# A change to a kernel

A Trainium2 kernel in raw Bass. Each change is traced through the code before it is run; then its result is given, and at the end why.

## The inputs

From the reference program:

~~~python
D_MODEL = 2048
BATCH = 1
SEQ = 256
DEPTH = 1
MLA_HEADS = 16
MLA_QK_DIM = 128
MLA_V_DIM = 128
MLA_Q_RANK = 512
MLA_KV_RANK = 256
IDX_HEADS = 16
IDX_DIM = 64
IDX_TOPK_MAX = 256
Q_BLOCK = 128
GLA_HEADS = 4
GLA_KEY_DIM = D_MODEL // 2
GLA_VAL_DIM = D_MODEL
GLA_GATE_RANK = 16
GLA_GATE_TAU = 16.0
GLA_CHUNK = 64
FFN_HIDDEN = -(-8 * D_MODEL // (3 * 256)) * 256
N_MIXERS = 2
DEEPNORM_ALPHA = (2 * DEPTH) ** 0.25
DEEPNORM_BETA = (8 * DEPTH) ** -0.25
NORM_EPS = 1e-5
kernel_name = "hybrid_dsa_gla_deepnorm"
_drawn_inputs = setup_inputs
def setup_inputs(seed: int = 0) -> dict:
    key = jax.random.key(seed)
    ks = iter(jax.random.split(key, 64))
    def nrm(shape, scale):
        return jax.random.normal(next(ks), shape, jnp.float32) * scale
    def gain(n):
        return 1.0 + nrm((n,), 0.02)
    D, F = D_MODEL, FFN_HIDDEN
    beta = DEEPNORM_BETA
    inp = {"x": nrm((BATCH, SEQ, D), 1.0)}
    inp["l0_w_in"] = nrm((D, MLA_Q_RANK + MLA_KV_RANK + IDX_DIM + IDX_HEADS), D ** -0.5)
    inp["l0_q_norm"] = gain(MLA_Q_RANK)
    inp["l0_kv_norm"] = gain(MLA_KV_RANK)
    inp["l0_w_uq"] = nrm((MLA_Q_RANK, MLA_HEADS * MLA_QK_DIM), MLA_Q_RANK ** -0.5)
    inp["l0_w_qidx"] = nrm((MLA_Q_RANK, IDX_HEADS * IDX_DIM), MLA_Q_RANK ** -0.5)
    inp["l0_w_uk"] = nrm((MLA_HEADS, MLA_QK_DIM, MLA_KV_RANK), MLA_KV_RANK ** -0.5)
    inp["l0_w_uv"] = nrm((MLA_HEADS, MLA_KV_RANK, MLA_V_DIM), MLA_KV_RANK ** -0.5)
    inp["l0_w_out"] = nrm((MLA_HEADS * MLA_V_DIM, D), beta * (MLA_HEADS * MLA_V_DIM) ** -0.5)
    inp["l0_ln1_g"] = gain(D)
    inp["l0_ln1_b"] = nrm((D,), 0.02)
    inp["l0_ffn_gate"] = nrm((D, F), D ** -0.5)
    inp["l0_ffn_up"] = nrm((D, F), D ** -0.5)
    inp["l0_ffn_down"] = nrm((F, D), beta * F ** -0.5)
    inp["l0_ln2_g"] = gain(D)
    inp["l0_ln2_b"] = nrm((D,), 0.02)
    inp["l1_w_in"] = nrm((D, 2 * GLA_KEY_DIM + 2 * GLA_VAL_DIM + GLA_GATE_RANK), D ** -0.5)
    inp["l1_w_gk_up"] = nrm((GLA_GATE_RANK, GLA_KEY_DIM), GLA_GATE_RANK ** -0.5)
    inp["l1_b_gk"] = nrm((GLA_KEY_DIM,), 0.1)
    inp["l1_head_norm"] = gain(GLA_VAL_DIM // GLA_HEADS)
    inp["l1_w_out"] = nrm((GLA_VAL_DIM, D), beta * GLA_VAL_DIM ** -0.5)
    inp["l1_ln1_g"] = gain(D)
    inp["l1_ln1_b"] = nrm((D,), 0.02)
    inp["l1_ffn_gate"] = nrm((D, F), D ** -0.5)
    inp["l1_ffn_up"] = nrm((D, F), D ** -0.5)
    inp["l1_ffn_down"] = nrm((F, D), beta * F ** -0.5)
    inp["l1_ln2_g"] = gain(D)
    inp["l1_ln2_b"] = nrm((D,), 0.02)
    return inp
def setup_inputs(seed=0):
    import zlib
    import numpy as np
    out = dict(_drawn_inputs(seed))
    spreads = {}
    factors = {'l0_q_norm': 5.219,
     'l0_kv_norm': 8.0,
     'l0_ln1_g': 2.674,
     'l0_ln1_b': 2.734,
     'l0_ln2_g': 2.791,
     'l0_ln2_b': 2.75}
    for name, (base, spread) in spreads.items():
        noise = np.random.default_rng([zlib.crc32(name.encode()), seed]).standard_normal(out[name].shape)
        drawn = base * np.exp(spread * noise) if base else spread * noise
        out[name] = __import__('jax').numpy.asarray(drawn.astype(out[name].dtype))
    for name, factor in factors.items():
        out[name] = (out[name] * factor).astype(out[name].dtype)
    return out
~~~

## The kernel

This version passes the check below. Parts that the changes do not touch are left out, as marked.

~~~python
from contextlib import ExitStack
import numpy as np
import concourse.bass as bass
from concourse import mybir
F32 = mybir.dt.float32
F32R = mybir.dt.float32r
ACT = mybir.ActivationFunctionType
ALU = mybir.AluOpType
AX = mybir.AxisListType
P = 128
D = 2048
S = 256
TOK = S // P
KD = D // P
Q_RANK = 512
KV_RANK = 256
IDX_DIM = 64
IDX_HEADS = 16
# ... lines 19 to 22 left out
KF = FFN // P
ALPHA = 2.0 ** 0.25
EPS = 1e-5
ATTN_SCALE = HD ** -0.5
IDX_SCALE = (IDX_HEADS ** -0.5) * (IDX_DIM ** -0.5)
W_IN = Q_RANK + KV_RANK + IDX_DIM + IDX_HEADS
KQ = Q_RANK // P
KV = KV_RANK // P
GH = 4
GROUPS = HEADS // GH
KEYS = S + P
MASKED = 1e30
NOT_CAUSAL = -3.0e38
TAKEN = -3.4e38
NOT_TAKEN = -3.2e38
# ... lines 38 to 46 stand in the diff
R_DOWN = R_FFN + 2 * KF
POOL_NORM = HEADS - GH
PIECE_AT = (0, 2, 4, 5)
RELU = 3
CHUNKS = D // 512
GC = 512
COL_GROUPS = D // GC
OUT_K = HALF // GC
OUT_HALVES = KD // OUT_K
DOWN_K = (2, 1) * 4 + (2, 2) * 8
DOWN_BLOCKS = len(DOWN_K) // 2
DOWN_K0 = tuple(sum(DOWN_K[:h]) for h in range(len(DOWN_K)))
HELD = len(DOWN_K) - 2 * RING
M_QIDX = 0
M_GROUP = M_QIDX + IDX_HEADS * IDX_DIM // P
# ... lines 62 to 74 stand in the diff
        def sb(name, shape, dt=F32):
            return ctx.enter_context(nc.sbuf_tensor(name, shape, dt))
        def sem(name):
            return ctx.enter_context(nc.semaphore(name))
        raw = sb("raw", [P, RING, RAW_ELEMS])
        w_hi = sb("w_hi", [P, RING, HALF], F32R)
        w_lo = sb("w_lo", [P, RING, HALF], F32R)
        base_a = nc.sbuf_base
        act_t = sb("act_t", [P, KD, 2, S], F32R)
        base_r = nc.sbuf_base
# ... lines 85 to 87 left out
        low = sb("low", [P, 2, S])
# ... lines 89 to 93 left out
        def at(base):
            offset = [base]
            def place(name, shape, dt=F32):
                t = nc.alloc_sbuf_tensor_at(name, shape, dt, offset=offset[0])
                offset[0] += int(np.prod(shape[1:])) * 4
                return t
            return place
        place = at(base_a)
        q_t = place("q_t", [P, 2, GH, S])
        k_t = place("k_t", [P, 2, GH, S])
        v_n = place("v_n", [P, 2, TOK, GH * HD])
        score = place("score", [P, KEYS])
        work = place("work", [P, KEYS])
# ... lines 107 to 112 stand in the diff
        gu_hi = place("gu_hi", [P, RING, HALF], F32R)
        gu_lo = place("gu_lo", [P, RING, HALF], F32R)
        place = at(base_r)
        down_hi = place("down_hi", [P, RING, HALF], F32R)
# ... lines 117 to 132 stand in the diff
        ln2_rows = at(base_a)("ln2_rows", [P, 2, D])
        ssq = small[:, 0:4]
        rms_v = small[:, 4:8]
        rstd4 = small[:, 8:12]
        rms_r = small[:, 24:28]
# ... lines 138 to 141 left out
        table_in = sb("table_in", [P, 2])
        row_min = sb("row_min", [P, 2, TOK])
        row_sum = sb("row_sum", [P, 2, TOK])
        row_inv = sb("row_inv", [P, 2, TOK])
# ... lines 146 to 152 stand in the diff
        ln1_rows_full = sem("ln1_rows_full")
        ln2_rows_full = sem("ln2_rows_full")
        out_done = sem("out_done")
        hi_done = sem("hi_done")
        lo_done = sem("lo_done")
        pe_used = sem("pe_used")
        ident_done = sem("ident_done")
        ssq_done = sem("ssq_done")
        rms_var = sem("rms_var")
# ... lines 162 to 172 stand in the diff
        comb_done = sem("comb_done")
        logits_full = sem("logits_full")
# ... lines 175 to 207 left out
        ffn_hi = sem("ffn_hi")
        ffn_lo = sem("ffn_lo")
# ... lines 210 to 231 stand in the diff
                g, j = divmod(v - 2 * R_GROUP, 4)
                return acc_full, M_GROUP + g * M_PER_GROUP + (2, 4, 8, 10)[j]
# ... lines 234 to 259 stand in the diff
                r = R_GROUP + 2 * g
                load(r, r % RING, RAW_ELEMS, a["w_uq"][g])
                load(r + 1, (r + 1) % RING, RAW_ELEMS, a["w_ukv"][g])
                if g == 0:
                    sp.dma_start(xn[:], a["x"].rearrange("(t p) d -> p t d", p=P)).then_inc(xn_full, 16)
# ... lines 265 to 268 left out
            sp.wait_ge(pv_full, HEADS)
# ... lines 270 to 273 left out
            def load_down(g, b):
                k0, k1 = DOWN_K0[2 * b], DOWN_K0[2 * b] + DOWN_K[2 * b] + DOWN_K[2 * b + 1]
# ... lines 276 to 279 left out
            sp.wait_ge(ffn_full, KF)
# ... lines 281 to 289 left out
            for t in range(TOK):
                for c in range(CHUNKS):
                    sp.wait_ge(y_done, CHUNKS * t + c + 1)
                    store(t, c)
# ... lines 294 to 368 stand in the diff
                    act.wait_ge(score_step, 2 * (h - RELU + 1))
                act.activation(relu[:, h % RELU, :], tp[:, h % 4, 0:KEYS], ACT.Relu,
                               scale=IDX_SCALE).then_inc(relu_done, 1)
            def piece(s):
# ... lines 373 to 377 left out
                else:
                    for t in range(TOK):
                        m = m0 + 8 + t
                        act.wait_ge(acc_full, m + 1)
# ... lines 382 to 386 left out
            for s in range(HEADS + 4):
                if s >= 4:
                    act.wait_ge(pv_full, s - 3)
                    act.activation(o_t[:, s - 4, 0, :], tp[:, 3, 0:S], ACT.Copy).then_inc(o_hi, 1)
                if 3 <= s < HEADS + 3:
                    act.wait_ge(pt_full, s - 2)
                    act.activation(prob_t[:, (s - 3) % 2, :], tp[:, 2, 0:KEYS], ACT.Copy).then_inc(pt_done, 1)
                if s < HEADS:
                    for t in range(TOK):
                        act.wait_ge(min_done, 2 * s + t + 1)
                        cols = slice(0, P) if t == 0 else slice(P, KEYS)
                        act.activation(prob[:, s % 3, cols], neg_s[:, s % 2, cols], ACT.Exp, scale=-1.0,
                                       bias=row_min[:, s % 2, t:t + 1],
                                       accum_out=row_sum[:, s % 2, t:t + 1]).then_inc(exp_done, 1)
# ... lines 401 to 405 left out
            def hi_loop(used, raw_count, half, slot, n=HALF, first=None):
                first = half * n if first is None else first
                if half == 0:
                    act.wait_ge(raw_full[slot], 16 * raw_count)
                act.wait_ge(*used)
# ... lines 411 to 417 stand in the diff
            with act.Fori(1, COL_GROUPS - 1) as g:
                for h in range(OUT_HALVES):
# ... lines 420 to 426 stand in the diff
            for h in range(OUT_HALVES):
                r = R_OUT + RING * (COL_GROUPS - 1) + h // 2
# ... lines 429 to 434 left out
            def sqrt_step(t, n):
                act.wait_ge(var_done, n)
                act.activation(ln_s[:, t:t + 1], ln_v[:, t:t + 1], ACT.Sqrt).then_inc(sqrt_done, 1)
            def turned_hi(t, c):
                act.wait_ge(xt_full, CHUNKS * t + c + 1)
                src = tp[:, c, :].rearrange("p (k s) -> p k s", s=P)
                act.activation(act_t[:, 4 * c:4 * c + 4, 0, t * P:(t + 1) * P], src, ACT.Copy).then_inc(xt_hi, 1)
# ... lines 442 to 456 left out
            def ffn_low_step(tile, c):
                act.wait_ge(ffn_full, tile + 1)
                act.activation(low[:], acc[:, 2 * c:2 * c + 2, S:2 * S], ACT.Copy).then_inc(ffn_low, 1)
# ... lines 460 to 462 left out
            def ffn_hi_step(tile):
                act.wait_ge(ffn_hid, tile + 1)
                act.activation(hid_flat[:, bass.ds(tile * 2 * S, S)], hid[:], ACT.Copy).then_inc(ffn_hi, 1)
# ... lines 466 to 472 stand in the diff
                        ffn_hi_step(tile - 2)
                ffn_low_step(tile - 1, 1 - c)
# ... lines 475 to 477 left out
                ffn_tile(1, i)
            def down_half(h, g):
# ... lines 480 to 486 stand in the diff
                if h == 0:
                    ffn_silu_step(KF - 2)
# ... lines 489 to 496 left out
                    down_half(h, g)
            for h in range(HELD + RING):
# ... lines 499 to 506 stand in the diff
            load_table(ACT.Sqrt)
            sqrt_step(0, 3)
# ... lines 509 to 563 stand in the diff
                dve.wait_ge(relu_done, h + 1)
                for t, cols in blocks:
                    w_idx = proj[:, t, w0 + h:w0 + h + 1]
# ... lines 567 to 574 left out
            def piece(s):
# ... lines 576 to 583 left out
                else:
                    for t in range(TOK):
                        m = m0 + 2 * GH + t
                        dve.wait_ge(low_done, m + 1)
                        dve.tensor_copy(v_n[:, g % 2, t, S:2 * S], acc[:, m % 4, S:2 * S]).then_inc(comb_done, 1)
            dve.wait_ge(score_masked, 2)
            for n in range(TOPK // 8):
# ... lines 591 to 593 left out
                for t, cols in blocks:
                    dve.max(top8[:, t, :], src[:, cols]).then_inc(top_step, 1)
                for t, cols in blocks:
                    dve.wait_ge(top_step, 4 * n + t + 1)
                    dve.match_replace(work[:, cols], top8[:, t, :], src[:, cols], TAKEN).then_inc(top_step, 1)
# ... lines 599 to 773 left out
            residual(COL_GROUPS - 1, 1, M_DOWN, TOK * COL_GROUPS)
            row_stats(1, 4)
# ... lines 776 to 783 stand in the diff
                               pattern=[[-1, P]], channel_multiplier=1).then_inc(ident_done, 1)
            blocks = ((0, slice(0, P), P), (1, slice(P, KEYS), S))
            pool.wait_ge(score_step, 2 * IDX_HEADS)
            for t, cols, n in blocks:
                pool.affine_select(out=score[:, cols], in_=score[:, cols], compare_op=ALU.is_ge,
                                   fill=NOT_CAUSAL, base=t * P, pattern=[[-1, n]], channel_multiplier=1)\
                    .then_inc(score_masked, 1)
# ... lines 791 to 797 stand in the diff
                lo_pool(v)
# ... lines 799 to 804 left out
            for s in range(POOL_NORM):
                pool.wait_ge(inv_done, s + 1)
                for t, cols, n in blocks:
                    pool.tensor_scalar(prob[:, s % 3, cols], prob[:, s % 3, cols],
                                       row_inv[:, (s + 1) % 2, t:t + 1], None, ALU.mult).then_inc(prob_done, 1)
        @block.tensor
        def _(pe):
            def pair(bank, w, e0, rhs, start, stop):
                wh = w_hi[:, w, e0:e0 + P]
                wl = w_lo[:, w, e0:e0 + P]
                if start:
                    pe.matmul(acc[:, bank, :], wh, rhs, start=True, stop=False)
                    return pe.matmul(acc[:, bank, 0:S], wl, rhs[:, 0, :], start=False, stop=False,
# ... lines 818 to 867 stand in the diff
                pe.wait_ge(comb_done, h // 2 + 1)
# ... lines 869 to 871 left out
                for t, c0, n in ((0, 0, P), (1, P, S)):
                    last = pe.matmul(tp[:, h % 4, c0:c0 + n], qidx_t[rows, h // 2, t * P:(t + 1) * P],
                                     kidx_t[rows, 0:n], start=True, stop=True)
                last.then_inc(logits_full, 1)
            def piece(s):
# ... lines 877 to 879 left out
                if j < 2:
                    project(v, 2, KQ, cq_t, m0 + 2 * j)
# ... lines 882 to 888 stand in the diff
                        pe.wait_ge(comb_done, m - 3)
                        steps = [(k, x, wp) for k in range(KV) for x, wp in ((0, w_hi), (0, w_lo), (1, w_hi))]
                        for n, (k, x, wp) in enumerate(steps):
                            last = pe.matmul(acc[:, m % 4, :], ckv_t[:, k, x, t * P:(t + 1) * P],
                                             wp[:, w, k * 512:(k + 1) * 512], start=(n == 0),
                                             stop=(n == len(steps) - 1))
                        last.then_inc(acc_full, 1)
            for s in range(4):
                piece(s)
            pe.wait_ge(relu_done, IDX_HEADS)
            def product(bank0, t, lhs, k, parts, w, n, start, stop):
                for x, part in ((0, parts[0]), (0, parts[1]), (1, parts[0])):
                    last = pe.matmul(acc[:, bank0 + t, :], lhs[:, k, x, t * P:(t + 1) * P],
# ... lines 902 to 904 left out
            def wide(bank0, lhs, w, k_n, stop):
                def of(t, k, n):
                    return product(bank0, t, lhs, k, (w_hi, w_lo), w, n, k == 0, stop and (k, n) == k_n[-1])
                if stop:
                    for k, n in k_n:
                        last = of(0, k, n)
                    last.then_inc(acc_t0_full, 1)
                    for k, n in k_n:
                        last = of(1, k, n)
                    last.then_inc(acc_full, 1)
# ... lines 915 to 919 left out
            def out_k(ks, g):
                h = ks[0] // OUT_K
                if ks[0] == 0 and g <= 1:
                    pe.wait_ge(comb_done, M_OUT - 2 + 2 * g)
# ... lines 924 to 1058 left out
            def down_group(g):
                both = range(TOK)
                pe.wait_ge(res_done, TOK * (COL_GROUPS - 1 + g))
                pe.wait_ge(ffn_comb, KF - 1 + g % 2)
                held = HELD if g == COL_GROUPS - 1 else len(DOWN_K) - 1
                for h in range(held):
                    pe.wait_ge(lo_done, 2 * R_DOWN + len(DOWN_K) * g + h + 1)
                    if g == 0 and h == 0:
                        pe.wait_ge(ffn_lo, KF - 2)
                    down_half(g, h, both).then_inc(pe_used, 1)
                for t in both:
                    for h in range(held, len(DOWN_K)):
                        if t == 0:
                            pe.wait_ge(lo_done, 2 * R_DOWN + len(DOWN_K) * g + h + 1)
                        if g == 0:
                            pe.wait_ge(ffn_lo, KF)
                        last = down_half(g, h, (t,))
                    last.then_inc(*((acc_t0_full, 1) if t == 0 else (acc_full, 1)))
# ... lines 1077 to 1079 left out
def kernel(**inputs):
# ... lines 1081 to 1088 left out
    uk = w["l0_w_uk"].reshape(GROUPS, GH, HD, KV, P).transpose(0, 4, 1, 3, 2).reshape(GROUPS, P, -1)
    uv = w["l0_w_uv"].reshape(GROUPS, GH, KV, P, HD).transpose(0, 3, 2, 1, 4).reshape(GROUPS, P, -1)
# ... lines 1091 to 1098 stand in the diff
        "w_out": k_tiles(w["l0_w_out"], GC),
        "w_gu": np.stack([gate, up], axis=1).reshape(2 * KF, P, -1),
# ... lines 1101 to 1115 left out
~~~

## The check

Each version is built for the chip and then run in the instruction-level simulator with its race detector on. The run must end, and the outputs must be finite and agree with the reference within bounds. A version can fail by a data race, a semaphore race, a deadlock, NaN or inf, wrong values, a read of memory that it has not written, or a refusal by the build. The simulator fills memory that was never written with NaN and refuses most reads of bytes that still belong to an earlier tile. The race detector takes semaphore waits and drains, with what follows from them, as order. Queue order serves between TensorE's matmuls and transposes, except in the row-tile case below; on another engine it does not order a compute instruction's write after an earlier compute instruction's read, whatever the distance. It also counts as data races, when nothing orders them, two engines on one PSUM bank and 32-partition quadrant, reads included; two matmuls from different row tiles of one tiling mode into one bank and quadrant; and two Pool instructions in which different Q7 cores both read or both write the same 16 partitions, the cores being counted from each operand's start partition. A wait on an engine's compute instruction covers its earlier compute instructions. Most reads of SBUF or PSUM bytes last written under another tensor's name are refused, padding included.

## Change 1, to the kernel above

~~~diff
--- before.py
+++ after.py
@@ -38,9 +38,15 @@
 RAW_ELEMS = 2048
 HALF = RAW_ELEMS // 2
 RING = 4
-X_BLOCKS = (0, 2)
-IN_BLOCKS = (1, 3, 4, 5, 6, 7, 8, 9)
-R_QIDX = 10
+IN_COLS = S + W_IN
+IN_SLOTS = 7
+IN_RING = 3
+IN_HELD = 6
+IN_CUT = S + Q_RANK
+TWO_PARTS = 4
+IN_SPLITS = KD + TWO_PARTS
+WARM = 8
+R_QIDX = IN_SPLITS // 2
 R_GROUP = 12
 R_OUT = R_GROUP + 2 * GROUPS
 R_FFN = R_OUT + KD
@@ -62,13 +68,15 @@
 M_PER_GROUP = 2 * GH + TOK
 M_OUT = M_GROUP + GROUPS * M_PER_GROUP
 M_DOWN = M_OUT + COL_GROUPS
-USED_FFN = KD + (OUT_HALVES - 1) * COL_GROUPS
+USED_FFN = KD - 1 + (OUT_HALVES - 1) * COL_GROUPS
 USED_DOWN = USED_FFN + 3 * (KF - 1)
-SPLIT_ORDER = (0, 2, 3, 1)
-SPLIT_PLACE = {v: n for n, v in enumerate(SPLIT_ORDER)}
-def ring_index(v):
-    x_before = sum(1 for b in X_BLOCKS for h in (0, 1) if 2 * b + h < v)
-    return v - x_before
+AFTER_IN = {R_QIDX: IN_SPLITS - 3, R_QIDX + 1: IN_SPLITS - 2, R_QIDX + 2: IN_SPLITS, R_QIDX + 3: IN_SPLITS}
+def in_parts(k):
+    if k < TWO_PARTS:
+        return (2 * k, 0, IN_CUT), (2 * k + 1, IN_CUT, IN_COLS)
+    return ((k + TWO_PARTS, 0, IN_COLS),)
+def fills(r):
+    return (r - R_QIDX) // RING + 1
 def layer_kernel(nc, a):
     ctx = ExitStack()
     with ctx:
@@ -107,6 +115,12 @@
         key_bias = place("key_bias", [P, KEYS])
         top8 = place("top8", [P, TOK, 8])
         place = at(base_a)
+        in_hi = place("in_hi", [P, IN_RING, IN_COLS], F32R)
+        in_lo = place("in_lo", [P, IN_RING, IN_COLS], F32R)
+        place = at(base_r)
+        held_hi = place("held_hi", [P, IN_HELD, IN_COLS], F32R)
+        held_lo = place("held_lo", [P, IN_HELD, IN_COLS], F32R)
+        place = at(base_a)
         out_hi = place("out_hi", [P, RING, HALF], F32R)
         out_lo = place("out_lo", [P, RING, HALF], F32R)
         place = at(base_r + HEADS * 2 * S * 4)
@@ -117,16 +131,17 @@
         down_lo = place("down_lo", [P, RING, HALF], F32R)
         place = at(base_r)
         o_t = place("o_t", [P, HEADS, 2, S], F32R)
+        relu = place("relu", [P, RELU, KEYS])
+        neg_s = place("neg_s", [P, 2, KEYS])
+        prob = place("prob", [P, 3, KEYS])
+        prob_t = place("prob_t", [P, 2, KEYS])
+        place = at(base_r + 2 * IN_HELD * IN_COLS * 4)
         PROJ = Q_RANK + KV_RANK + 2 * IDX_DIM + IDX_HEADS
         proj = place("proj", [P, TOK, PROJ])
         cq_t = place("cq_t", [P, KQ, 2, S], F32R)
         ckv_t = place("ckv_t", [P, KV, 2, S], F32R)
         kidx_t = place("kidx_t", [P, S])
         qidx_t = place("qidx_t", [P, IDX_HEADS * IDX_DIM // P, S])
-        relu = place("relu", [P, RELU, KEYS])
-        neg_s = place("neg_s", [P, 2, KEYS])
-        prob = place("prob", [P, 3, KEYS])
-        prob_t = place("prob_t", [P, 2, KEYS])
         sq = place("sq", [P, Q_RANK])
         rms_g = place("rms_g", [P, KQ + KV])
         ln1_rows = at(base_r + (KF * 2 * S - 2 * D) * 4)("ln1_rows", [P, 2, D])
@@ -146,7 +161,9 @@
         acc = ctx.enter_context(nc.psum_tensor("acc", [P, 4, 512], F32))
         tp = ctx.enter_context(nc.psum_tensor("tp", [P, 4, 512], F32))
         raw_full = [sem(f"raw_full{i}") for i in range(RING)]
-        first_full = [sem(f"first_full{i}") for i in range(2)]
+        in_first = sem("in_first")
+        in_full = [sem(f"in_full{i}") for i in range(IN_SLOTS)]
+        warm_set = sem("warm_set")
         table_set = sem("table_set")
         rms_full = sem("rms_full")
         xn_full = sem("xn_full")
@@ -162,11 +179,13 @@
         rms_sqrt = sem("rms_sqrt")
         rms_inv = sem("rms_inv")
         proj_done = sem("proj_done")
-        proj_q_done = sem("proj_q_done")
+        proj_q0_done = sem("proj_q0_done")
+        proj_q1_done = sem("proj_q1_done")
         proj_t = sem("proj_t")
         c_hi = sem("c_hi")
         c_lo = sem("c_lo")
-        in_t0_full = sem("in_t0_full")
+        in_q_full = sem("in_q_full")
+        in_kv_full = sem("in_kv_full")
         acc_full = sem("acc_full")
         acc_t0_full = sem("acc_t0_full")
         low_done = sem("low_done")
@@ -210,22 +229,21 @@
         y_scaled = sem("y_scaled")
         y_done = sem("y_done")
         block = ctx.enter_context(nc.Block())
-        in_raw = {b: n for n, b in enumerate(IN_BLOCKS)}
+        raw_in = raw[:].rearrange("p r e -> p (r e)")[:, 0:IN_SLOTS * IN_COLS]\
+            .rearrange("p (n e) -> p n e", e=IN_COLS)
         hid_flat = hid_t[:].rearrange("p k h s -> p (k h s)")
         def flat(name):
             return a[name].rearrange("n p e -> (n p) e")
         w_out_rows, w_gu_rows, w_down_rows = flat("w_out"), flat("w_gu"), flat("w_down")
         def used_out(g, h):
             n = OUT_HALVES - 1
-            return (pe_used, KD + n * g + h + 1) if h < n else (acc_full, M_OUT + g + 1)
+            return (pe_used, KD - 1 + n * g + h + 1) if h < n else (acc_full, M_OUT + g + 1)
         def used_ffn(tile, j):
             return (pe_used, USED_FFN + 3 * (tile - 1) + j + 1) if j < 3 else (ffn_full, tile + 1)
         def used_down(g, h):
             n = len(DOWN_K) - 1
             return (pe_used, USED_DOWN + n * g + h + 1) if h < n else (acc_full, M_DOWN + g + 1)
         def used_static(v):
-            if v < 2 * R_QIDX:
-                return pe_used, sum(1 for b in IN_BLOCKS for h in (0, 1) if 2 * b + h <= v)
             if v < 2 * R_GROUP:
                 return acc_full, 2 * (v - 2 * R_QIDX) + 2
             if v < 2 * R_OUT:
@@ -234,26 +252,19 @@
             return used_out(*divmod(v - 2 * R_OUT, OUT_HALVES))
         @block.sync
         def _(sp):
-            def load(r, slot, dst_elems, src, first=False):
-                if not first:
-                    sp.wait_ge(lo_done, len(SPLIT_ORDER) if isinstance(r, int) and r == 4 else 2 * r - 6)
+            def load(r, slot, dst_elems, src):
+                sp.wait_ge(lo_done, AFTER_IN.get(r, 2 * r - 6) if isinstance(r, int) else 2 * r - 6)
                 sp.dma_start(raw[:, slot, 0:dst_elems], src).then_inc(raw_full[slot], 16)
-            for v in SPLIT_ORDER:
-                r, half = divmod(v, 2)
-                src = a["x_t"][0] if r in X_BLOCKS else a["w_in"][0]
-                n = HALF if r in X_BLOCKS else W_IN
-                full = raw_full[r] if half == 1 else first_full[r]
-                sp.dma_start(raw[:, r, half * n:(half + 1) * n], src[:, half * n:(half + 1) * n])\
-                    .then_inc(full, 16)
+            sp.dma_start(raw_in[:, 0, 0:IN_CUT], a["x_w"][0][:, 0:IN_CUT]).then_inc(in_first, 16)
+            sp.dma_start(raw_in[:, 0, IN_CUT:IN_COLS], a["x_w"][0][:, IN_CUT:IN_COLS]).then_inc(in_full[0], 16)
+            for k in range(1, KD):
+                if k >= IN_SLOTS:
+                    sp.wait_ge(lo_done, in_parts(k - IN_SLOTS)[-1][0] + 1)
+                sp.dma_start(raw_in[:, k % IN_SLOTS, :], a["x_w"][k]).then_inc(in_full[k % IN_SLOTS], 16)
             def rows(dst, first, full):
                 for n in range(2):
                     row = a["ln_rows"][first + n:first + n + 1, :].broadcast_to([P, D])
                     sp.dma_start(dst[:, n, :], row).then_inc(full, 16)
-            for r in range(len(SPLIT_ORDER) // 2, R_QIDX):
-                if r in X_BLOCKS:
-                    load(r, r % RING, RAW_ELEMS, a["x_t"][X_BLOCKS.index(r)], first=r < RING)
-                else:
-                    load(r, r % RING, 2 * W_IN, a["w_in"][in_raw[r]], first=r < RING)
             for n in range(2):
                 load(R_QIDX + n, (R_QIDX + n) % RING, RAW_ELEMS, a["w_qidx"][n])
             for g in range(GROUPS):
@@ -294,75 +305,90 @@
             sp.wait_ge(out_done, 16 * 8)
         @block.scalar
         def _(act):
+            def load_table(func):
+                act.activation(table_in[:, 1:2], table_in[:, 0:1], func)
             act.wait_ge(table_set, 1)
+            load_table(ACT.Sqrt)
+            def hi_in(k):
+                slot = k % IN_SLOTS
+                for v, c0, c1 in in_parts(k):
+                    if v == 0:
+                        act.wait_ge(in_first, 16)
+                    else:
+                        act.wait_ge(in_full[slot], 16 * (k // IN_SLOTS + 1))
+                    if k < KD - IN_HELD:
+                        if k >= IN_RING:
+                            act.wait_ge(pe_used, k - IN_RING + 1)
+                        dst = in_hi[:, k % IN_RING, c0:c1]
+                    else:
+                        dst = held_hi[:, k - KD + IN_HELD, c0:c1]
+                    act.activation(dst, raw_in[:, slot, c0:c1], ACT.Copy).then_inc(hi_done, 1)
             def hi_static(v):
                 r, half = divmod(v, 2)
-                if v in SPLIT_ORDER:
-                    act.wait_ge(raw_full[r] if half == 1 else first_full[r], 16)
-                elif half == 0:
-                    act.wait_ge(raw_full[r % RING], 16 * (r // RING + 1))
-                if r in X_BLOCKS:
-                    k0 = 8 * X_BLOCKS.index(r) + 4 * half
-                    src = raw[:, r % RING, half * HALF:(half + 1) * HALF].rearrange("p (k s) -> p k s", s=S)
-                    act.activation(act_t[:, k0:k0 + 4, 0, :], src, ACT.Copy).then_inc(hi_done, 1)
-                    return
-                w = ring_index(v)
-                if w >= RING:
-                    prev = next(u for u in range(v) if ring_index(u) == w - RING and u // 2 not in X_BLOCKS)
-                    act.wait_ge(*used_static(prev))
-                n = W_IN if r < R_QIDX else HALF
-                act.activation(w_hi[:, w % RING, 0:n], raw[:, r % RING, half * n:(half + 1) * n],
+                if half == 0:
+                    act.wait_ge(raw_full[r % RING], 16 * fills(r))
+                if v >= 2 * R_QIDX + RING:
+                    act.wait_ge(*used_static(v - RING))
+                act.activation(w_hi[:, v % RING, :], raw[:, r % RING, half * HALF:(half + 1) * HALF],
                                ACT.Copy).then_inc(hi_done, 1)
             def take_low(m):
                 act.wait_ge(acc_full, m + 1)
                 if m >= 2:
                     act.wait_ge(comb_done, m - 1)
                 act.activation(low[:, m % 2, :], acc[:, m % 4, S:2 * S], ACT.Copy).then_inc(low_done, 1)
-            def load_table(func):
-                act.activation(table_in[:, 1:2], table_in[:, 0:1], func)
-            for v in SPLIT_ORDER + tuple(range(len(SPLIT_ORDER), 2 * R_QIDX)):
-                hi_static(v)
-            hi_static(2 * R_QIDX)
-            hi_static(2 * R_QIDX + 1)
-            load_table(ACT.Sqrt)
+            for k in range(KD):
+                hi_in(k)
+            for half in range(4):
+                hi_static(2 * R_QIDX + half)
+            def square(n, src, width):
+                if n > 0:
+                    act.wait_ge(ssq_done, n)
+                act.activation(sq[:, 0:width], src, ACT.Square,
+                               accum_out=ssq[:, n:n + 1]).then_inc(ssq_done, 1)
+            c_kv, c_idx = Q_RANK, Q_RANK + KV_RANK
+            c_end = c_idx + 2 * IDX_DIM + IDX_HEADS
+            def take_kv(t):
+                act.wait_ge(in_kv_full, t + 1)
+                act.activation(proj[:, t, c_kv:c_idx + IDX_DIM], acc[:, 2 * t + 1, 0:KV_RANK + IDX_DIM],
+                               ACT.Copy).then_inc(proj_done, 1)
+                act.activation(proj[:, t, c_idx + IDX_DIM:c_end], acc[:, 2 * t + 1, KV_RANK:W_IN - Q_RANK],
+                               ACT.Copy).then_inc(proj_done, 1)
+                act.wait_ge(proj_done, 2 * t + 1)
+                square(TOK + t, proj[:, t, c_kv:c_idx], KV_RANK)
             for t in range(TOK):
-                if t == 0:
-                    act.wait_ge(in_t0_full, 1)
-                else:
-                    act.wait_ge(pe_used, KD)
-                act.activation(sq[:, 0:Q_RANK], acc[:, 2 * t, :], ACT.Square,
-                               accum_out=ssq[:, 2 * t:2 * t + 1]).then_inc(ssq_done, 1)
-                act.wait_ge(ssq_done, 2 * t + 1)
-                act.activation(sq[:, 0:KV_RANK], acc[:, 2 * t + 1, 0:KV_RANK], ACT.Square,
-                               accum_out=ssq[:, 2 * t + 1:2 * t + 2]).then_inc(ssq_done, 1)
-                act.wait_ge(ssq_done, 2 * t + 2)
-            act.wait_ge(rms_var, 2)
-            act.activation(rms_v, rstd4, ACT.Sqrt).then_inc(rms_sqrt, 1)
-            for t in range(TOK):
-                c = Q_RANK + KV_RANK
-                act.activation(proj[:, t, c:c + IDX_DIM], acc[:, 2 * t + 1, KV_RANK:KV_RANK + IDX_DIM],
-                               ACT.Copy).then_inc(proj_done, 1)
-                act.activation(proj[:, t, c + IDX_DIM:c + 2 * IDX_DIM + IDX_HEADS],
-                               acc[:, 2 * t + 1, KV_RANK:KV_RANK + IDX_DIM + IDX_HEADS],
-                               ACT.Copy).then_inc(proj_done, 1)
+                act.wait_ge(in_q_full, t + 1)
+                square(t, acc[:, 2 * t, :], Q_RANK)
+            act.wait_ge(rms_var, 1)
+            act.activation(rms_v[:, 0:TOK], rstd4[:, 0:TOK], ACT.Sqrt).then_inc(rms_sqrt, 1)
             act.wait_ge(rms_inv, 4)
-            for t in range(TOK):
-                act.activation(proj[:, t, Q_RANK:Q_RANK + KV_RANK], acc[:, 2 * t + 1, 0:KV_RANK], ACT.Copy,
-                               scale=rstd4[:, 2 * t + 1:2 * t + 2]).then_inc(proj_done, 1)
+            act.activation(proj[:, 0, 0:Q_RANK], acc[:, 0, :], ACT.Copy,
+                           scale=rstd4[:, 0:1]).then_inc(proj_q0_done, 1)
+            take_kv(0)
             act.wait_ge(rms_full, 16)
-            for n in range(KQ + KV):
+            def c_hi_step(n):
                 act.wait_ge(proj_t, (n | 1) + 1)
                 dst = cq_t[:, n, 0, :] if n < KQ else ckv_t[:, n - KQ, 0, :]
                 act.activation(dst, tp[:, n // 2, (n % 2) * S:(n % 2 + 1) * S], ACT.Copy,
                                scale=rms_g[:, n:n + 1]).then_inc(c_hi, 1)
-            act.wait_ge(proj_t, KQ + KV + 1)
-            act.activation(kidx_t[:], tp[:, 3, 0:S], ACT.Copy).then_inc(c_hi, 1)
-            hi_static(2 * R_QIDX + 2)
-            hi_static(2 * R_QIDX + 3)
-            for m in range(M_GROUP):
+            for n in range(KQ):
+                c_hi_step(n)
+            take_kv(1)
+            act.wait_ge(rms_var, 2)
+            act.activation(rms_v[:, TOK:2 * TOK], rstd4[:, TOK:2 * TOK], ACT.Sqrt).then_inc(rms_sqrt, 1)
+            take_low(0)
+            act.wait_ge(rms_inv, 8)
+            for t in range(TOK):
+                act.activation(proj[:, t, c_kv:c_idx], proj[:, t, c_kv:c_idx], ACT.Copy,
+                               scale=rstd4[:, TOK + t:TOK + t + 1]).then_inc(proj_done, 1)
+            for m in range(1, M_GROUP):
                 take_low(m)
                 if m % 2 == 1:
                     hi_static(2 * R_GROUP + m // 2)
+                if m == 4:
+                    for n in range(KQ, KQ + KV):
+                        c_hi_step(n)
+                    act.wait_ge(proj_t, KQ + KV + 1)
+                    act.activation(kidx_t[:], tp[:, 3, 0:S], ACT.Copy).then_inc(c_hi, 1)
             for h in range(IDX_HEADS):
                 act.wait_ge(logits_full, h + 1)
                 if h >= RELU:
@@ -411,7 +437,7 @@
                 act.activation(w_hi[:, (2 * slot + half) % RING, 0:n], raw[:, slot, first:first + n],
                                ACT.Copy).then_inc(hi_done, 1)
             def out_half(h, g):
-                hi_loop(used_out(g, h - 4) if h >= 4 else used_out(g - 1, h + 4), R_OUT // RING + 1 + g,
+                hi_loop(used_out(g, h - 4) if h >= 4 else used_out(g - 1, h + 4), fills(R_OUT + h // 2) + g,
                         h % 2, h // 2)
             out_half(6, 0)
             out_half(7, 0)
@@ -420,7 +446,7 @@
                     out_half(h, g)
             def hi_static_to(dst, used, r, half):
                 if half == 0:
-                    act.wait_ge(raw_full[r % RING], 16 * (r // RING + 1))
+                    act.wait_ge(raw_full[r % RING], 16 * fills(r))
                 if used is not None:
                     act.wait_ge(*used)
                 act.activation(dst, raw[:, r % RING, half * HALF:(half + 1) * HALF], ACT.Copy).then_inc(hi_done, 1)
@@ -466,7 +492,7 @@
             def ffn_tile(c, i):
                 tile = 2 * i + c
                 for j in range(4):
-                    hi_loop(used_ffn(tile - 1, j), R_FFN // RING + 1 + i, j % 2, 2 * c + j // 2)
+                    hi_loop(used_ffn(tile - 1, j), fills(R_FFN + 2 * c + j // 2) + i, j % 2, 2 * c + j // 2)
                     if j == 0:
                         ffn_silu_step(tile - 2)
                     if j == 1:
@@ -480,7 +506,7 @@
                 n = len(DOWN_K)
                 used = used_down(g, h - 4) if h >= 4 else \
                     used_ffn(KF - 1, h) if isinstance(g, int) and g == 0 else used_down(g - 1, h + n - 4)
-                hi_loop(used, R_DOWN // RING + 1 + DOWN_BLOCKS // RING * g + h // 8, h % 2, h // 2 % RING,
+                hi_loop(used, fills(R_DOWN + h // 2) + DOWN_BLOCKS // RING * g, h % 2, h // 2 % RING,
                         n=DOWN_K[h] * GC, first=h % 2 * HALF)
             for h in range(len(DOWN_K)):
                 down_half(h, 0)
@@ -499,8 +525,8 @@
                 down_half(h, COL_GROUPS - 1)
             for h in range(HELD + RING, len(DOWN_K)):
                 if h % 2 == 0:
-                    act.wait_ge(raw_full[h // 2 % RING], 16 * (R_DOWN // RING + 1 + DOWN_BLOCKS // RING *
-                                                               (COL_GROUPS - 1) + h // 8))
+                    act.wait_ge(raw_full[h // 2 % RING],
+                                16 * fills(R_DOWN + DOWN_BLOCKS * (COL_GROUPS - 1) + h // 2))
                 act.activation(down_hi[:, h - HELD - RING, 0:DOWN_K[h] * GC],
                                raw[:, h // 2 % RING, h % 2 * HALF:h % 2 * HALF + DOWN_K[h] * GC],
                                ACT.Copy).then_inc(hi_done, 1)
@@ -509,55 +535,64 @@
             sqrt_step(1, 4)
         @block.vector
         def _(dve):
+            dve.memset(low[:], 0.0).then_inc(warm_set, 1)
+            def lo_in(k):
+                for v, c0, c1 in in_parts(k):
+                    dve.wait_ge(hi_done, v + 1)
+                    if k < KD - IN_HELD:
+                        hi_, lo_ = in_hi[:, k % IN_RING, c0:c1], in_lo[:, k % IN_RING, c0:c1]
+                    else:
+                        n = k - KD + IN_HELD
+                        hi_, lo_ = held_hi[:, n, c0:c1], held_lo[:, n, c0:c1]
+                    dve.tensor_tensor(lo_, raw_in[:, k % IN_SLOTS, c0:c1], hi_, ALU.subtract).then_inc(lo_done, 1)
             def lo_static(v):
                 r, half = divmod(v, 2)
-                dve.wait_ge(hi_done, SPLIT_PLACE.get(v, v) + 1)
-                if r in X_BLOCKS:
-                    k0 = 8 * X_BLOCKS.index(r) + 4 * half
-                    src = raw[:, r % RING, half * HALF:(half + 1) * HALF].rearrange("p (k s) -> p k s", s=S)
-                    dve.tensor_tensor(act_t[:, k0:k0 + 4, 1, :], src, act_t[:, k0:k0 + 4, 0, :],
-                                      ALU.subtract).then_inc(lo_done, 1)
-                    return
-                w = ring_index(v)
-                n = W_IN if r < R_QIDX else HALF
-                dve.tensor_tensor(w_lo[:, w % RING, 0:n], raw[:, r % RING, half * n:(half + 1) * n],
-                                  w_hi[:, w % RING, 0:n], ALU.subtract).then_inc(lo_done, 1)
+                dve.wait_ge(hi_done, v + 1)
+                dve.tensor_tensor(w_lo[:, v % RING, :], raw[:, r % RING, half * HALF:(half + 1) * HALF],
+                                  w_hi[:, v % RING, :], ALU.subtract).then_inc(lo_done, 1)
             def combine(m, dst):
                 dve.wait_ge(low_done, m + 1)
                 dve.tensor_tensor(dst, acc[:, m % 4, 0:S], low[:, m % 2, :], ALU.add).then_inc(comb_done, 1)
-            for v in SPLIT_ORDER + tuple(range(len(SPLIT_ORDER), 2 * R_QIDX + 2)):
-                lo_static(v)
-            dve.wait_ge(ssq_done, 4)
-            for n, width in enumerate((Q_RANK, KV_RANK)):
-                dve.tensor_scalar(rstd4[:, n:4:2], ssq[:, n:4:2], 1.0 / width, EPS, ALU.mult, ALU.add)\
-                   .then_inc(rms_var, 1)
-            dve.wait_ge(rms_sqrt, 1)
-            dve.reciprocal(rms_r, rms_v).then_inc(rms_inv, 1)
-            dve.wait_ge(rms_inv, 1)
-            dve.tensor_tensor(rms_v, rms_r, rms_r, ALU.mult).then_inc(rms_inv, 1)
-            dve.wait_ge(rms_inv, 2)
-            dve.scalar_tensor_tensor(out=rms_v, in0=rms_v, scalar=-0.5, in1=rstd4, op0=ALU.mult,
-                                     op1=ALU.mult).then_inc(rms_inv, 1)
-            dve.wait_ge(rms_inv, 3)
-            dve.scalar_tensor_tensor(out=rstd4, in0=rms_v, scalar=1.5, in1=rms_r, op0=ALU.add,
-                                     op1=ALU.mult).then_inc(rms_inv, 1)
-            dve.wait_ge(rms_inv, 4)
-            for t in range(TOK):
-                dve.tensor_scalar(proj[:, t, 0:Q_RANK], acc[:, 2 * t, :], rstd4[:, 2 * t:2 * t + 1], None,
-                                  ALU.mult).then_inc(proj_q_done, 1)
-            for n in range(KQ + KV):
-                dve.wait_ge(c_hi, (n | 1) + 1)
+            for k in range(KD):
+                lo_in(k)
+            for half in range(4):
+                lo_static(2 * R_QIDX + half)
+            def rms_chain(n, width):
+                cols = slice(TOK * n, TOK * n + TOK)
+                mean, root, inv = rstd4[:, cols], rms_v[:, cols], rms_r[:, cols]
+                dve.wait_ge(ssq_done, TOK * n + TOK)
+                dve.tensor_scalar(mean, ssq[:, cols], 1.0 / width, EPS, ALU.mult, ALU.add).then_inc(rms_var, 1)
+                dve.wait_ge(rms_sqrt, n + 1)
+                dve.reciprocal(inv, root).then_inc(rms_inv, 1)
+                dve.wait_ge(rms_inv, 4 * n + 1)
+                dve.tensor_tensor(root, inv, inv, ALU.mult).then_inc(rms_inv, 1)
+                dve.wait_ge(rms_inv, 4 * n + 2)
+                dve.scalar_tensor_tensor(out=root, in0=root, scalar=-0.5, in1=mean, op0=ALU.mult,
+                                         op1=ALU.mult).then_inc(rms_inv, 1)
+                dve.wait_ge(rms_inv, 4 * n + 3)
+                dve.scalar_tensor_tensor(out=mean, in0=root, scalar=1.5, in1=inv, op0=ALU.add,
+                                         op1=ALU.mult).then_inc(rms_inv, 1)
+                dve.wait_ge(rms_inv, 4 * n + 4)
+            def c_lo_step(n):
+                dve.wait_ge(c_hi, n + 1)
                 hi_, lo_ = (cq_t[:, n, 0, :], cq_t[:, n, 1, :]) if n < KQ else \
                     (ckv_t[:, n - KQ, 0, :], ckv_t[:, n - KQ, 1, :])
                 dve.scalar_tensor_tensor(out=lo_, in0=tp[:, n // 2, (n % 2) * S:(n % 2 + 1) * S],
                                          scalar=rms_g[:, n:n + 1], in1=hi_, op0=ALU.mult,
                                          op1=ALU.subtract).then_inc(c_lo, 1)
-            lo_static(2 * R_QIDX + 2)
-            lo_static(2 * R_QIDX + 3)
+            rms_chain(0, Q_RANK)
+            dve.tensor_scalar(proj[:, 1, 0:Q_RANK], acc[:, 2, :], rstd4[:, 1:2], None,
+                              ALU.mult).then_inc(proj_q1_done, 1)
+            for n in range(KQ):
+                c_lo_step(n)
+            rms_chain(1, KV_RANK)
             for m in range(M_GROUP):
                 combine(m, qidx_t[:, m, :])
                 if m % 2 == 1:
                     lo_static(2 * R_GROUP + m // 2)
+                if m == 4:
+                    for n in range(KQ, KQ + KV):
+                        c_lo_step(n)
             w0 = Q_RANK + KV_RANK + 2 * IDX_DIM
             blocks = ((0, slice(0, P)), (1, slice(P, KEYS)))
             for h in range(IDX_HEADS):
@@ -776,8 +811,8 @@
             normalize(1, ln2_rows, y_scaled, y_done)
         @block.gpsimd
         def _(pool):
+            pool.memset(table_in[:], 1.0).then_inc(table_set, 1)
             pool.dma_start(rms_g[:], a["rms_g_t"]).then_inc(rms_full, 16)
-            pool.memset(table_in[:], 1.0).then_inc(table_set, 1)
             pool.memset(ident[:], 0.0).then_inc(ident_done, 1)
             pool.wait_ge(ident_done, 1)
             pool.affine_select(out=ident[:], in_=ident[:], compare_op=ALU.not_equal, fill=1.0, base=0,
@@ -791,7 +826,7 @@
             def lo_pool(v):
                 pool.wait_ge(hi_done, v + 1)
                 pool.wait_ge(lo_done, v)
-                w = ring_index(v) % RING
+                w = v % RING
                 pool.tensor_tensor(w_lo[:, w, :], raw[:, v // 2 % RING, v % 2 * HALF:(v % 2 + 1) * HALF],
                                    w_hi[:, w, :], ALU.subtract).then_inc(lo_done, 1)
             for v in range(2 * R_GROUP + 4, 2 * R_GROUP + 7):
@@ -818,50 +853,79 @@
                                      skip_group_check=True)
                 pe.matmul(acc[:, bank, 0:S], wl, rhs[:, 0, :], start=False, stop=False, skip_group_check=True)
                 return pe.matmul(acc[:, bank, :], wh, rhs, start=False, stop=stop)
-            spans = ((0, 0, Q_RANK), (1, Q_RANK, W_IN))
-            steps = [(k, t) for k in range(KD - 2) for t in range(TOK)]
-            steps += [(k, t) for t in range(TOK) for k in (KD - 2, KD - 1)]
-            for k, t in steps:
-                v = 2 * IN_BLOCKS[k // 2] + k % 2
-                w = ring_index(v) % RING
-                pe.wait_ge(lo_done, SPLIT_PLACE.get(v, v) + 1)
-                if k == 4 and t == 0:
-                    pe.wait_ge(lo_done, len(SPLIT_ORDER))
-                for x_part, w_part in ((0, w_hi), (0, w_lo), (1, w_hi)):
-                    for b, c0, c1 in spans:
-                        last = pe.matmul(acc[:, 2 * t + b, 0:c1 - c0],
-                                         act_t[:, k, x_part, t * P:(t + 1) * P], w_part[:, w, c0:c1],
-                                         start=(k == 0 and x_part == 0 and w_part is w_hi),
-                                         stop=(k == KD - 1 and x_part == 1))
-                if t == TOK - 1:
-                    last.then_inc(pe_used, 1)
-                elif k == KD - 1:
-                    last.then_inc(in_t0_full, 1)
-            pe.wait_ge(ident_done, 2)
+            pe.wait_ge(warm_set, 1)
+            for _ in range(WARM):
+                pe.matmul(tp[:, 0, 0:S], low[:, 0, 0:P], low[:, 1, :], start=True, stop=True)
+            def in_product(k, t, b):
+                c0, c1 = ((S, IN_CUT), (IN_CUT, IN_COLS))[b]
+                tok = slice(t * P, (t + 1) * P)
+                if k < KD - IN_HELD:
+                    hi_, lo_ = in_hi[:, k % IN_RING, :], in_lo[:, k % IN_RING, :]
+                else:
+                    hi_, lo_ = held_hi[:, k - KD + IN_HELD, :], held_lo[:, k - KD + IN_HELD, :]
+                for x, w in ((hi_, hi_), (hi_, lo_), (lo_, hi_)):
+                    last = pe.matmul(acc[:, 2 * t + b, 0:c1 - c0], x[:, tok], w[:, c0:c1],
+                                     start=(k == 0 and x is hi_ and w is hi_), stop=(k == KD - 1 and x is lo_))
+                return last
+            def in_wait(k, part):
+                parts = in_parts(k)
+                if part < len(parts):
+                    pe.wait_ge(lo_done, parts[part][0] + 1)
+            first_held = KD - IN_HELD
+            for k in range(first_held):
+                for b in range(2):
+                    in_wait(k, b)
+                    for t in range(TOK):
+                        last = in_product(k, t, b)
+                last.then_inc(pe_used, 1)
+            early = IN_HELD // 2
+            for k in range(first_held, first_held + early):
+                in_wait(k, 0)
+                for t in range(TOK):
+                    in_product(k, t, 0)
             for t in range(TOK):
-                for n in range(KQ + KV + 1):
-                    if n == 0:
-                        pe.wait_ge(proj_q_done, t + 1)
-                    if n == KQ:
-                        pe.wait_ge(proj_done, 2 * TOK + t + 1)
+                for k in range(first_held + early, KD):
+                    if t == 0:
+                        in_wait(k, 0)
+                    last = in_product(k, t, 0)
+                last.then_inc(in_q_full, 1)
+            def turn(t, tiles):
+                for n in tiles:
                     last = pe.transpose(tp[:, n // 2, (n % 2) * S + t * P:(n % 2) * S + (t + 1) * P],
                                         proj[:, t, n * P:(n + 1) * P], ident[:])
                     if t == TOK - 1:
                         last.then_inc(proj_t, 1)
+            for k in range(first_held, KD):
+                last = in_product(k, 0, 1)
+            last.then_inc(in_kv_full, 1)
+            pe.wait_ge(ident_done, 2)
+            pe.wait_ge(proj_q0_done, 1)
+            turn(0, range(KQ))
+            for k in range(first_held, KD):
+                last = in_product(k, 1, 1)
+                last.then_inc(*((pe_used, 1) if k < KD - 1 else (in_kv_full, 1)))
+            pe.wait_ge(proj_q1_done, 1)
+            turn(1, range(KQ))
             def project(v, tiles, kts, act_tiles, m0):
-                w = ring_index(v) % RING
+                w = v % RING
                 pe.wait_ge(lo_done, v + 1)
                 for n in range(tiles):
                     m = m0 + n
                     if m >= 4:
                         pe.wait_ge(comb_done, m - 3)
+                    elif m % 2 == 1:
+                        pe.wait_ge(proj_done, m + 1)
                     for k in range(kts):
+                        if m == 0:
+                            pe.wait_ge(c_lo, k + 1)
                         last = pair(m % 4, w, (n * kts + k) * P, act_tiles[:, k, :, :], k == 0, k == kts - 1)
                     last.then_inc(acc_full, 1)
-            pe.wait_ge(proj_done, 3 * TOK)
-            pe.wait_ge(c_lo, KQ)
             for half in range(4):
                 project(2 * R_QIDX + half, 2, KQ, cq_t, M_QIDX + 2 * half)
+                if half == 1:
+                    pe.wait_ge(proj_done, 3 * TOK)
+                    for t in range(TOK):
+                        turn(t, range(KQ, KQ + KV + 1))
             pe.wait_ge(c_hi, KQ + KV + 1)
             pe.wait_ge(c_lo, KQ + KV)
             for h in range(IDX_HEADS):
@@ -882,7 +946,7 @@
                 elif j == 2:
                     project(v, GH, KV, ckv_t, m0 + GH)
                 else:
-                    w = ring_index(v) % RING
+                    w = v % RING
                     pe.wait_ge(lo_done, v + 1)
                     for t in range(TOK):
                         m = m0 + 2 * GH + t
@@ -1091,8 +1155,7 @@
     gate, up = (k_tiles(w[n], P) for n in ("l0_ffn_gate", "l0_ffn_up"))
     arrays = {
         "x": x,
-        "x_t": x.T.reshape(2, 8, P, S).transpose(0, 2, 1, 3).reshape(2, P, -1),
-        "w_in": w["l0_w_in"].reshape(8, 2, P, W_IN).transpose(0, 2, 1, 3).reshape(8, P, -1),
+        "x_w": np.concatenate([x.T.reshape(KD, P, S), w["l0_w_in"].reshape(KD, P, W_IN)], axis=2),
         "w_qidx": k_tiles(w["l0_w_qidx"], P).reshape(2, 4, P, -1).transpose(0, 2, 1, 3).reshape(2, P, -1),
         "w_uq": uq,
         "w_ukv": np.concatenate([uk, uv], axis=2),
~~~

### Trace

1. The hunks, in order.
- Constants: `IN_COLS` = 256 + 848 = 1104, `IN_CUT` = 768, `IN_SPLITS` = 20, `R_QIDX` = 10, `USED_FFN` one lower, `AFTER_IN` = {10:17, 11:18, 12:20, 13:20}, `in_parts`, `fills`.
- New SBUF aliases `in_hi`/`in_lo` at `base_a`, `held_hi`/`held_lo` at `base_r`; `proj` and its followers moved behind them.
- New semaphores `in_first`, `in_full[7]`, `warm_set`, `proj_q0_done`, `proj_q1_done`, `in_q_full`, `in_kv_full`; view `raw_in`; `used_out` base 15.
- SP: 17 loads into `raw_in`.
- ACT: `hi_in`, `square`, `take_kv`, `c_hi_step`, a reordered norm phase; `fills` in all `raw_full` waits.
- DVE: memset of `low`, `lo_in`, `rms_chain`, `c_lo_step` with wait `n + 1` in place of `(n | 1) + 1`.
- Pool: memset before DMA; `w = v % RING`.
- PE: warm-up into `tp` bank 0, `in_product`, `turn`, new waits in `project`.
- Host: `x_w` of shape [16, 128, 1104].

2. `raw_in` and SP. Seven slots take 7 × 1104 = 7728 elements of 8192. Tile k ≥ 7 waits for `lo_done` at the last part of k−7 plus one: k=7 waits 2, k=11 waits 9, k=15 waits 13. The subtract follows `hi_done`, so both readers of the slot are finished. Block r=10 overwrites elements 4096–6143, slots 3, 4, 5, last held by k=10, 11, 12; k=12 is v=16, count 17, as in `AFTER_IN`. r=11 covers slots 5, 6 (k=13, count 18). r=12 and r=13 cover slots 0–3 (k=15, count 20). All four match.

3. ACT load waits. v=0 waits `in_first`; v=1 waits `in_full[0]` ≥ 16; k=14 waits `in_full[0]` ≥ 48, after the fills k=0, 7, 14. One DMA is in flight per semaphore. `fills(10..13)` = 1, `fills(14)` = 2 on slot 2, which r=10 filled first. In `out_half`, R_OUT = 20: h=0 gives `fills(20)` = 3 (r=12, 16, 20 on slot 0), h=4 gives `fills(22)` = 4 (r=10, 14, 18, 22 on slot 2). The counts agree.

4. `pe_used`. The ring tiles k=0..9 give 10 increments, the `in_product(k, 1, 1)` loop gives 5 more, total 15 = `KD - 1`. `hi_in(k)` for k=3..9 waits `k - 2`, the count after tile k−3, which guards `in_hi`, and `in_lo` through `hi_done`.

5. Aliases. The held tiles take 2 × 6 × 1104 × 4 = 52992 bytes. `o_t` is 32768 bytes; `relu`, `neg_s`, `prob`, `prob_t` add 10 × 384 × 4 = 15360, ending at 48128, below `proj` at 52992. `relu` is first written after `logits_full`, whose matmuls follow all held-tile matmuls in PE queue order. The size of the `base_r` region is in lines left out.

6. Warm-up. `low` is zeroed under its own name and `warm_set` orders the PE reads. `take_low(0)` overwrites `low` after `acc_full` ≥ 1, a later PE instruction, which covers the warm matmuls. Both operands are F32 in SBUF, the output 256 columns in PSUM.

7. `acc` banks in the norm phase. ACT squares bank 0 after `in_q_full` ≥ 1, while PE may still write bank 2, and bank 2 after `in_q_full` ≥ 2; PE then writes bank 1, and bank 3 after `proj_q0_done`. DVE reads bank 2 after `ssq_done` ≥ 2 while ACT reads bank 0, then bank 1 after `in_kv_full`. `project` m=0 overwrites bank 0 after `proj_q0_done`; m=1 waits `proj_done` ≥ 2, m=3 waits `proj_done` ≥ 4, the two `take_kv` copies each; m=2 follows `proj_q1_done`. No bank of `acc` is shared unordered.

8. `tp` writes against ACT. `turn(1, range(4))` raises `proj_t` to 1, 2 (bank 0) and 3, 4 (bank 1). `c_hi_step(0)` and `(1)` wait `proj_t` ≥ 2, steps 2 and 3 wait ≥ 4. PE has left each bank before ACT reads it.

9. `tp` reads, ACT against DVE. Tile n lies in `tp[:, n // 2, (n % 2) * S:...]`, so n=0 and n=1 are columns 0–255 and 256–511 of bank 0, on all 128 partitions. ACT runs `c_hi_step(0)` (`c_hi` → 1) and then `c_hi_step(1)`, whose only wait is `act.wait_ge(proj_t, (n | 1) + 1)` = 2, already met. DVE `c_lo_step(0)` waits `dve.wait_ge(c_hi, n + 1)` = 1 and reads bank 0, columns 0–255. Is that read ordered against ACT's read of columns 256–511?
- ACT after DVE: `c_hi_step` holds no wait on `c_lo` or on any DVE semaphore past `rms_inv` ≥ 4, which precedes `c_lo_step`.
- DVE after ACT: DVE's waits so far are `rms_sqrt` ≥ 1, `ssq_done` ≥ 2 and `c_hi` ≥ 1, all from ACT instructions before `c_hi_step(1)`.
The removed line `dve.wait_ge(c_hi, (n | 1) + 1)` gave 2 for n=0 and supplied this order. The Trainium skill, "PSUM — Partial Sum Buffer", states that two engines on one bank and quadrant collide even read against read and at disjoint columns, and the check counts it as a data race. The pair is unordered on every schedule.

10. The same pattern repeats: `c_lo_step(2)` waits `c_hi` ≥ 3 while `c_hi_step(3)` reads bank 1; `c_lo_step(4)` waits ≥ 5 while `c_hi_step(5)` reads bank 2. For odd n the wait equals the old value.

11. Does a deadlock come earlier? PE waits `proj_q0_done` (ACT, after `rms_inv` ≥ 4, needing only `in_q_full`), then `proj_q1_done` (DVE, after `rms_chain(0)`). ACT's four `hi_static` calls need r=10, 11, which need `lo_done` 17, 18, reached without PE beyond tile 6. `take_kv(0)` needs `in_kv_full` ≥ 1, issued before PE's wait on `proj_q0_done`. Execution reaches the pair of step 9.

12. Shared counters. `in_kv_full`, `proj_done`, `ssq_done` and `rms_inv` each have one incrementing engine in a fixed order. The `sq` rewrites are chained by `act.wait_ge(ssq_done, n)`. The in-place scale of `proj[:, t, c_kv:c_idx]` follows `rms_inv` ≥ 8, which follows `ssq_done` ≥ 4, so the squares have read it.

13. Later phase, briefly. PE waits `proj_done` ≥ 6 after m=3; ACT gives 5 and 6 after `take_low(0)` and `rms_inv` ≥ 8. `take_low(4)` needs `acc_full` ≥ 5, issued after the kv `turn`, so `proj_t` reaches 7 in time. The transposes into bank 3 for t=0 and t=1 finish before any ACT read of bank 2, since `take_low(4)` precedes it.

14. Weighing. Loads, counts, aliases and `acc` banks close in steps 2–8, and no hang precedes the norm phase. The first fault met, certain on every schedule, is DVE's read of `tp` bank 0 in `c_lo_step(0)` against ACT's read of the same bank in `c_hi_step(1)`; banks 1 and 2 repeat it later. A build refusal over space cannot be formed from the printed lines. The forecast is a data race by PSUM bank conflict.

Verdict before the run: it fails with a data race (chance of passing: 4 in 100).

### Result

The version failed with a data race.

~~~text
PsumBankConflict: PSUM bank conflict (core 0): DVE READ(tp) and the earlier Activation READ(tp) both use PSUM bank 4, partitions 0-31, and nothing orders them: the earlier instruction is Activation instruction #34 and engine DVE is only synchronized with Activation instructions through #33.
Prior Instruction I-539 : ACT Activation wait:S[proj_t]>=2 out=[dt.float32r@cq_t_72_set+512:[[2048, 128], [1, 256]]] in=[dt.float32@tp_set+256:[[2048, 128], [1, 256]], 0, dt.float32@rms_g_77_set+1:[[6, 128], [1, 1]], 0] func=ActivationFunctionType.Copy  update:S[c_hi]++1
Current Instruction I-1461 : DVE TensorScalarPtr wait:S[c_hi]>=1 out=[dt.float32r@cq_t_72_set+256:[[2048, 128], [1, 256]]] in=[dt.float32@tp_set:[[2048, 128], [1, 256]], dt.float32@rms_g_77_set:[[6, 128], [1, 1]], dt.float32r@cq_t_72_set:[[2048, 128], [1, 256]]] op0=AluOpType.mult reverse0=False op1=AluOpType.subtract reverse1=False apply_transpose=False is_tensor_scalar_addr=False is_scalar_tensor_tensor=True is_tensor_tensor_scan=False negate_second_output=False  update:S[c_lo]++1
~~~

## Trying a fix

Step 9 found this: the DVE read of `tp` is `c_lo_step(0)`, waiting `S[c_hi]>=1`, and the Activation read at `tp_set+256` is `c_hi_step(1)`, instruction #34 where DVE knows #33. Step 10's even steps need the same cure: the pair's count.

~~~diff
--- before.py
+++ after.py
@@ -575,5 +575,5 @@
                 dve.wait_ge(rms_inv, 4 * n + 4)
             def c_lo_step(n):
-                dve.wait_ge(c_hi, n + 1)
+                dve.wait_ge(c_hi, (n | 1) + 1)
                 hi_, lo_ = (cq_t[:, n, 0, :], cq_t[:, n, 1, :]) if n < KQ else \
                     (ckv_t[:, n - KQ, 0, :], ckv_t[:, n - KQ, 1, :])
~~~

DVE now starts on a bank of `tp` after both ACT reads of it, so counts 2, 4 and 6 close all three pairs. No cycle appears: `c_hi_step(1)`, `(3)` and `(5)` wait only for `proj_t`, which PE raises without `c_lo`. The waits of `project` on `c_lo` come later. The remaining risk is a fault in the later phases that this one hid, such as the moved `qidx_t` against `ln1_rows`, whose load is left out. Chance of passing: 87 in 100.

The patched version passed the check.

The pass confirms the cause and that the restored pair wait cures it in the simulator; the patched version was not run on a chip. It gives up the per-tile handoff, nothing else. The forecast's "which PE raises without `c_lo`" fails for counts 5 and 6: the kv `turn` follows `pe.wait_ge(c_lo, k + 1)`, met by `c_lo_step(0)` to `(3)`. A `c_lo` wait before odd `c_hi_step`s is another, untested place.

## Why change 1 failed

The deciding rule is the check's, and the Trainium skill, "PSUM — Partial Sum Buffer", agrees: two engines on one bank and quadrant collide, reads and disjoint columns included. Before the change, `dve.wait_ge(c_hi, (n | 1) + 1)` kept VectorE out until both ScalarE copies of the pair had ended. A chip would be harmed where the reads overlap in time: status 1004 and mostly wrong read data.

The trace in hindsight. Step 9 decided it and named the pair that the run reported. Its list of DVE's waits is incomplete: it omits `hi_done`, raised by ScalarE instructions before `c_hi_step(1)`, and DVE's own `rms_inv`; neither orders the pair. The repeats of step 10 were not reached by the failing run, and the patched version orders them by the same line.

Step 5 left the size of the `base_r` region to left-out lines, and step 14 left space open; both versions were built and ran, so no refusal occurred. Step 5 also passes over `ln1_rows`, which the moved `qidx_t` now overlaps. The load that fills `ln1_rows` is in left-out lines, and the patched version's run reported no fault there. The patched version changes one wait, so the counts of steps 2–4 stand in it.

To carry over. When a wait between two engines that access PSUM is loosened to one count per tile, map each tile to its bank and quadrants and check that every later access of the first engine to the bank and quadrant the second engine enters is still ordered against the second engine's access, reads included; disjoint columns of one bank and quadrant do not separate them.
